# A change to a kernel

A Trainium2 kernel in raw Bass. Each change is traced through the code before it is run; then its result is given, and at the end why.

## The inputs

From the reference program:

~~~python
D_MODEL = 1024
BATCH = 1
SEQ = 256
DEPTH = 2
MEM_LEN = 256
HEAD_DIM = 64
N_SELF_HEADS = 12
N_KV_HEADS_SWA = 3
N_CROSS_HEADS = 4
SWA_WINDOW = 128
BLOCK = 128
ROPE_THETA = 10000.0
D_FF = 3584
N_EXPERTS = 8
TOP_K = 2
RMS_EPS = 1e-6
N_MIXERS = 2
MAX_START = 4096
SELF_W = N_SELF_HEADS * HEAD_DIM
KV_W_SWA = N_KV_HEADS_SWA * HEAD_DIM
CROSS_W = N_CROSS_HEADS * HEAD_DIM
IN_W_SWA = SELF_W + 2 * KV_W_SWA + CROSS_W
IN_W_SB = 3 * SELF_W + CROSS_W
MIX_W = SELF_W + CROSS_W
kernel_name = "hybrid_swa_stickbreak_memx_moe"
_drawn_inputs = setup_inputs
def setup_inputs(seed: int = 0) -> dict:
    key = jax.random.key(seed)
    ks = jax.random.split(key, 32)
    f32 = jnp.float32
    def nrm(k, shape, fan_in):
        return jax.random.normal(k, shape, f32) * (fan_in ** -0.5)
    def gain(k):
        return 1.0 + 0.05 * jax.random.normal(k, (D_MODEL,), f32)
    x = jax.random.normal(ks[0], (BATCH, SEQ, D_MODEL), f32)
    mem = jax.random.normal(ks[1], (BATCH, MEM_LEN, D_MODEL), f32)
    start = jax.random.randint(ks[2], (BATCH, 1), 0, MAX_START, dtype=jnp.int32)
    positions = start + jnp.arange(SEQ, dtype=jnp.int32)[None, :]
    return {
        "x": x,
        "mem": mem,
        "positions": positions,
        "l0_attn_pre_g": gain(ks[3]),
        "l0_mem_g": gain(ks[4]),
        "l0_w_in": nrm(ks[5], (D_MODEL, IN_W_SWA), D_MODEL),
        "l0_w_mem_kv": nrm(ks[6], (D_MODEL, 2 * CROSS_W), D_MODEL),
        "l0_sinks": 0.5 * jax.random.normal(ks[7], (N_SELF_HEADS,), f32),
        "l0_w_out": nrm(ks[8], (MIX_W, D_MODEL), MIX_W),
        "l0_attn_post_g": gain(ks[9]),
        "l0_ffn_pre_g": gain(ks[10]),
        "l0_w_gate": nrm(ks[11], (D_MODEL, D_FF), D_MODEL),
        "l0_w_up": nrm(ks[12], (D_MODEL, D_FF), D_MODEL),
        "l0_w_down": nrm(ks[13], (D_FF, D_MODEL), D_FF),
        "l0_ffn_post_g": gain(ks[14]),
        "l1_attn_pre_g": gain(ks[15]),
        "l1_mem_g": gain(ks[16]),
        "l1_w_in": nrm(ks[17], (D_MODEL, IN_W_SB), D_MODEL),
        "l1_w_mem_kv": nrm(ks[18], (D_MODEL, 2 * CROSS_W), D_MODEL),
        "l1_w_out": nrm(ks[19], (MIX_W, D_MODEL), MIX_W),
        "l1_attn_post_g": gain(ks[20]),
        "l1_ffn_pre_g": gain(ks[21]),
        "l1_w_router": nrm(ks[22], (D_MODEL, N_EXPERTS), D_MODEL),
        "l1_w_gate": nrm(ks[23], (N_EXPERTS, D_MODEL, D_FF), D_MODEL),
        "l1_w_up": nrm(ks[24], (N_EXPERTS, D_MODEL, D_FF), D_MODEL),
        "l1_w_down": nrm(ks[25], (N_EXPERTS, D_FF, D_MODEL), D_FF),
        "l1_ffn_post_g": gain(ks[26]),
    }
def setup_inputs(seed=0):
    import zlib
    import numpy as np
    out = dict(_drawn_inputs(seed))
    spreads = {}
    factors = {'l1_mem_g': 8.0}
    for name, (base, spread) in spreads.items():
        noise = np.random.default_rng([zlib.crc32(name.encode()), seed]).standard_normal(out[name].shape)
        drawn = base * np.exp(spread * noise) if base else spread * noise
        out[name] = __import__('jax').numpy.asarray(drawn.astype(out[name].dtype))
    for name, factor in factors.items():
        out[name] = (out[name] * factor).astype(out[name].dtype)
    return out
~~~

## The kernel

This version passes the check below. Parts that the changes do not touch are left out, as marked.

~~~python
from contextlib import ExitStack
import concourse.bass as bass
from concourse import mybir
P = 128
D = 1024
KD = D // P
S = 256
NT = S // P
HD = 64
NH = 12
NKV = 3
NC = 4
# ... lines 13 to 16 left out
NB = FF // FB
CB = FB // P
NE = 8
CAP = P
MAX_JOBS = NE + NE // 2 - 1
NJ = MAX_JOBS + 1
SLOTS = 2 * S
# ... lines 24 to 27 left out
PW = KD * FB // 2
RAW = 6
CUT = 3
NPC = 6 * NB
CUT1 = 15
CUT0 = 8
BASE1 = CUT0 + NPC
# ... lines 35 to 54 left out
NORMS = ["l0_mem_g", "l0_attn_pre_g", "l0_attn_post_g", "l0_ffn_pre_g", "l1_mem_g", "l0_ffn_post_g",
         "l1_attn_pre_g", "l1_attn_post_g", "l1_ffn_pre_g", "l1_ffn_post_g"]
MEM0, PRE0, POST0, FPRE0, MEM1, FPOST0, PRE1, POST1, FPRE1, FPOST1 = range(len(NORMS))
NORM_ORDER = [(MEM0, 0), (MEM0, 1), (PRE0, 0), (PRE0, 1), (POST0, 0), (FPRE0, 0), (POST0, 1), (FPRE0, 1),
              (MEM1, 0), (MEM1, 1), (FPOST0, 0), (PRE1, 0), (FPOST0, 1), (PRE1, 1),
              (POST1, 0), (POST1, 1), (FPRE1, 0), (FPRE1, 1), (FPOST1, 0), (FPOST1, 1)]
NORM_COUNT = {x: n + 1 for n, x in enumerate(NORM_ORDER)}
NG = 2
PAIRS = (4, 5, 0, 1, 2, 3)
# ... lines 64 to 69 stand in the diff
    def __init__(self, filled, drained):
        self.filled, self.drained = filled, drained
        self.count = [0] * len(filled)
        self.at = {}
    def fill(self, label, bank, j=0):
        n = self.count[bank]
# ... lines 76 to 78 left out
    def full(self, label, j=0):
        bank, n = self.at[label]
        return self.filled[bank], n + j * TURN[bank]
    def empty(self, label, j=0):
        bank, n = self.at[label]
        return self.drained[bank], n + j * TURN[bank]
    def full_sem(self, label):
        return self.filled[self.at[label][0]]
    def empty_sem(self, label):
        return self.drained[self.at[label][0]]
def trunk(nc, t):
    with ExitStack() as ctx:
        def sb(name, shape, dt=F32):
            return ctx.enter_context(nc.sbuf_tensor(name, shape, dt))
        def sem(name):
            return ctx.enter_context(nc.semaphore(name))
        raw = sb("raw", [P, RAW, PW])
        w_hi = sb("w_hi", [P, CUT, PW], F32R)
        w_lo = sb("w_lo", [P, CUT, PW], F32R)
        x_hi = sb("x_hi", [P, KD, S], F32R)
        x_lo = sb("x_lo", [P, KD, S], F32R)
        h_hi = sb("h_hi", [P, 2, FB], F32R)
        h_lo = sb("h_lo", [P, 2, FB], F32R)
        hres = sb("hres", [P, NT, D])
# ... lines 103 to 107 left out
        gains = sb("gains", [P, NG, D])
        work = sb("work", [P, 5632])
        ident = sb("ident", [P, P])
# ... lines 111 to 118 left out
        before = work[:, P:2 * P]
# ... lines 120 to 131 left out
        rstd = sb("rstd", [P, len(NORMS), NT])
# ... lines 133 to 159 left out
        job_f = sb("job_f", [P, 4])
        job_i = sb("job_i", [P, 4], I32)
        entry = sb("entry", [P, NT, 2, 4], I32)
        blank = sb("blank", [P, NJ, 4], I32)
        table_in = blank
        goal_of = sb("goal_of", [P, NJ], I32)
# ... lines 166 to 171 stand in the diff
        memT = reg_a[:, :].rearrange("p (k s) -> p k s", k=KD)
        xT = reg_b[:, :].rearrange("p (k s) -> p k s", k=KD)
        probs = reg_a[:, :].rearrange("p (u b h k) -> p u b h k", u=2, b=2, h=2)
        probsT0 = reg_b[:, :].rearrange("p (u b h k q) -> p u b h k q", u=2, b=2, h=2, k=2)
        probsT1 = xn[:, :, :].rearrange("p u (b h k q) -> p u b h k q", b=2, h=2, k=2)
        rope_q = xn[:, 0, :].rearrange("p (u c) -> p u c", u=2)
# ... lines 178 to 181 left out
        qT = work[:, 0:1536].rearrange("p (c s) -> p c s", c=6)
        kT = work[:, 1536:3072].rearrange("p (c s) -> p c s", c=6)
        v = work[:, 3072:4608].rearrange("p (t c) -> p t c", t=NT)
        kmT = work[:, 4608:5120].rearrange("p (c s) -> p c s", c=2)
        vm = work[:, 5120:5632].rearrange("p (t c) -> p t c", t=NT)
        qcT = mixT[:, 6:8, :]
        kdup = mixT[:, 0:3, :].rearrange("p k s -> p (k s)").rearrange("p (t g u c) -> p t g u c", t=NT, g=NKV, u=2)
        act0 = work[:, 0:1024].rearrange("p (t c) -> p t c", t=2)
        hid0 = work[:, 1024:3072].rearrange("p (u t c) -> p u t c", u=2, t=NT)
        act1 = act0
        hid1 = work[:, 1024:2048].rearrange("p (u c) -> p u c", u=2)
# ... lines 193 to 199 stand in the diff
        part0, part1 = xn, memb
        spare = reg_a[:, :].rearrange("p (t d) -> p t d", t=NT)
        xs = nc.dram_tensor("xs", (S, D), F32, kind="Internal").ap()
        ys = nc.dram_tensor("ys", (SLOTS + P, D), F32, kind="Internal").ap()
        table = nc.dram_tensor("table", (NJ * P, 4), I32, kind="Internal").ap()
        def unit(u, layer, i, tt):
# ... lines 206 to 212 left out
        def bank(b, lo=0, hi=512):
            return psum[:, b, lo:hi]
        filled = [sem(f"bank{b}_filled") for b in range(8)]
        drained = [sem(f"bank{b}_drained") for b in range(8)]
        raw_full = [sem(f"raw{s}_full") for s in range(RAW)]
        hi_ok = sem("hi_ok")
        lo_ok = sem("lo_ok")
        used = sem("used")
        part_hi = sem("part_hi")
        x_in, mem_in = [[sem(f"{name}{tt}_in") for tt in range(NT)] for name in ("x", "mem")]
        small_in = sem("small_in")
        first_x_gain_in = sem("first_x_gain_in")
        gain_in = [sem(f"gain{i}_in") for i in range(NG)]
        consts, ident_ok = sem("consts"), sem("ident_ok")
        summed, rstd_ok, scaled, added = sem("summed"), sem("rstd_ok"), sem("scaled"), sem("added")
        act_chain, dve_chain, pool_chain = sem("act_chain"), sem("dve_chain"), sem("pool_chain")
        angles, sines = sem("angles"), sem("sines")
        roped = sem("roped")
        max_ok, norm_ok = sem("max_ok"), sem("norm_ok")
        soft_a, soft_b, stick_a, stick_b = sem("soft_a"), sem("soft_b"), sem("stick_a"), sem("stick_b")
        silu_ok = sem("silu_ok")
        gap_ok, gexp_ok, chosen_ok, tables_ok = sem("gap_ok"), sem("gexp_ok"), sem("chosen_ok"), sem("tables_ok")
        pick_ok = sem("pick_ok")
        silu1_ok = sem("silu1_ok")
        stored = sem("stored")
        rows_out, blank_ok, entries_ok = sem("rows_out"), sem("blank_ok"), sem("entries_ok")
        moved, table_back, table_ok = sem("moved"), sem("table_back"), sem("table_ok")
# ... lines 240 to 246 stand in the diff
            w = w.rearrange("(k p) n -> p k n", p=P)
            return [w[:, 4 * half:4 * half + 4, lo:hi] for half in range(2)]
        def down_rows(w, b):
            w = w[b * FB:(b + 1) * FB, :].rearrange("(p c) n -> p c n", c=CB)
            return [w[:, 2 * half:2 * half + 2, :] for half in range(2)]
        pieces = []
# ... lines 253 to 255 left out
        place = {x: n for n, x in enumerate(pieces)}
        assert len(pieces) == NPC
# ... lines 258 to 262 left out
        for lo, hi in IN0:
            loads += cols(t["l0_w_in"], lo, hi)
        for lo in (0, 512):
            loads += cols(t["l0_w_out"], lo, lo + 512)
# ... lines 267 to 285 left out
        job_free = {}
# ... lines 287 to 291 left out
        def cut0_parts(i):
            lo, hi = CUT0_COLS[i]
            return [x[:, CUT0_SLOT[i], lo:hi] for x in (w_hi, w_lo)]
        def cut0_raw(i):
            lo, hi = CUT0_COLS[i]
# ... lines 297 to 313 left out
        def _(pe):
# ... lines 315 to 334 left out
            def turn(norm, tag, banks, tiles=range(NT), src=xn):
                for tt in tiles:
                    pe.wait_ge(scaled, NORM_COUNT[norm, tt])
# ... lines 338 to 345 left out
            def turned(tag, tt=None):
                for u in range(NT):
                    if tt in (None, u):
                        for hf in range(2):
                            pe.wait_ge(*bk.empty((tag, u, hf)))
            def memory_kv(layer, srcT, banks):
# ... lines 352 to 354 left out
                for half in range(2):
# ... lines 356 to 365 left out
                    for tt in range(NT):
                        for k in ks:
                            ins = pe.matmul(bank(banks[1], tt * 256, (tt + 1) * 256),
                                            srcT[:, k, tt * P:(tt + 1) * P], w.at(k, 256, 512),
                                            start=(tt == 0 and k == 0), stop=(k == KD - 1),
                                            skip_group_check=True)
# ... lines 372 to 380 left out
            def in_block(tag, banks, i, half):
# ... lines 382 to 393 left out
                if half == 0:
                    ins.then_inc(used, 1)
# ... lines 396 to 425 left out
            def scores(u, layer, i, tt, q, k, keys):
                lo, hi = keys
# ... lines 428 to 453 left out
            def weigh(u, i, nk, val, kt0, bb=None):
                bb = 6 + u % 2 if bb is None else bb
                begin(("o", u), bb)
                for b in range(2):
                    pe.wait_ge(*bk.empty(("pT", u, b)))
# ... lines 459 to 500 left out
            for label in (("qT", "a", 0), ("qT", "a", 1), ("kT", 0), ("kT", 1), ("in", "k", 0), ("in", "k", 1)):
                pe.wait_ge(*bk.empty(label))
            def unit_scores(unit):
                u, layer, i, tt, q, k, keys, val, kt0 = unit
                if (i, tt) == (1, 0):
                    for x in range(NT):
                        pe.wait_ge(*bk.empty(("qT", "b", x)))
                if (i, tt) == (NKV, 0):
                    for label in (("qcT", 0), ("kmT", 0), ("vm", 0)):
                        pe.wait_ge(*bk.empty(label))
# ... lines 511 to 528 left out
            for i in range(NKV):
                pe.wait_ge(*bk.empty(("o", UNITS0[NT * i][0])))
# ... lines 531 to 533 left out
            for i in range(NKV):
                pe.wait_ge(*bk.empty(("o", UNITS0[NT * i + 1][0])))
            mix_part(0, 1, {0: w[0]}, head_k, 2)
            weigh_unit(UNITS0[-1])
            pe.wait_ge(*bk.empty(("o", UNITS0[-2][0])))
            mix_part(0, 0, w, memory_k, 0)
            pe.wait_ge(*bk.empty(("o", UNITS0[-1][0])))
# ... lines 541 to 544 left out
            def gate_up(kind, b, tt, halves=range(2)):
# ... lines 546 to 549 left out
                for half in halves:
# ... lines 551 to 557 left out
                    if half == 0 and tt == NT - 1:
                        ins.then_inc(used, 1)
# ... lines 560 to 565 left out
            def turn_hidden(b, tt):
                pe.wait_ge(*bk.empty(("u0", b, tt)))
# ... lines 568 to 572 left out
            def down(b, tt):
# ... lines 574 to 576 left out
                pe.wait_ge(*bk.empty(("h0T", b, tt)))
                for half in range(2):
# ... lines 579 to 589 left out
                    if tt == NT - 1:
                        if b == NB - 1 and half == 1:
                            cut_free[m] = bk.full(("y0", tt, 1))
                        else:
                            ins.then_inc(used, 1)
# ... lines 595 to 670 left out
            def stick_scores(p):
                for b in range(2):
# ... lines 673 to 675 left out
                    pe.matmul(bank(bb, 0, 256), kT[r, p, 0:P], qT[r, p, :], start=True, stop=False,
                              skip_group_check=True)
# ... lines 678 to 703 left out
            def drained_all(*labels):
                for label in labels:
                    pe.wait_ge(*bk.empty(label))
# ... lines 707 to 765 left out
            ins.then_inc(used, 1)
# ... lines 767 to 773 left out
            ins.then_inc(used, 1)
# ... lines 775 to 830 left out
            n_jobs = pe.value_load(job_i[0:1, 3:4], min_val=NE, max_val=MAX_JOBS)
            for hf in range(2):
                pe.wait_ge(*bk.empty(("pre-gather", hf)))
            def expert_job(j, last):
                def jbegin(label, b):
                    pe.wait_ge(*bk.fill(label, b, j))
                def jcut(m, kind):
                    pe.wait_ge(lo_ok, NPC * j + (BASE + m + 1))
                    return cut_at(m, kind)
                def use(ins, m):
                    ins.then_inc(used, 1)
# ... lines 842 to 858 left out
                def expert_turn(b):
                    jbegin(("T", b), 7)
                    pe.wait_ge(*bk.empty(("u", b), j))
# ... lines 862 to 865 left out
                def expert_down(b, half):
# ... lines 867 to 869 left out
                    if half == 0:
                        pe.wait_ge(*bk.empty(("T", b), j))
# ... lines 872 to 885 left out
                def next_rows():
                    pe.wait_ge(rows_in, 16 * j + 16)
                    for hf in range(2):
                        jbegin(("gather", hf), 4 + hf)
                        for c in range(4):
                            k = 4 * hf + c
                            ins = pe.transpose(bank(4 + hf, c * P, (c + 1) * P), x_rows[:, k * P:(k + 1) * P],
                                               ident[:, :])
                        end(ins, ("gather", hf))
                for b in range(NB):
                    expert_rows("g", b)
                    if last and b == 0:
                        pe.wait_ge(pick_last_ok, 1)
                        begin(("pickT",), 6)
                        for tt in range(NT):
                            ins = pe.transpose(bank(6, tt * P, (tt + 1) * P), pick_last[:, tt, :], ident[:, :])
                        end(ins, ("pickT",))
# ... lines 903 to 905 left out
                    if b >= 1:
                        expert_down(b - 1, 0)
                        if b == NB - 1:
                            expert_turn(b)
                            if not last:
                                next_rows()
                        expert_down(b - 1, 1)
                expert_down(NB - 1, 0)
                expert_down(NB - 1, 1)
                if not last:
                    for hf in range(2):
# ... lines 917 to 929 stand in the diff
            assert tuple(bk.count[b] - base[b] for b in range(8)) == TURN
            assert n_used[0] - used_before == USED_TURN
            bk.count = list(base)
            n_used[0] = used_before
            expert_job(n_jobs - 1, True)
        @block.scalar
        def _(act):
# ... lines 937 to 941 left out
            def copy(label, out, src, scale=None):
                act.wait_ge(*bk.full(label))
                act.activation(out, src, ACT.Copy, scale=1.0 if scale is None else scale)\
                    .then_inc(bk.empty_sem(label), 1)
            def square_sum(norm, tt, out, src):
                act.activation(out, src, ACT.Square, accum_out=ssq[:, norm, tt:tt + 1]).then_inc(summed, 1)
# ... lines 948 to 952 left out
            def exps(u, i, layer, nk):
                K = nk * P
                if u >= 2 and u != UNITS1[0][0] and u != UNITS1[1][0]:
                    for b in range(2):
                        act.wait_ge(*bk.full(("pT", u - 2, b)))
# ... lines 958 to 960 left out
                for b in range(2):
# ... lines 962 to 966 left out
                    ins.then_inc(bk.empty_sem(("s", u, b)), 1)
# ... lines 968 to 992 left out
            def raise_part(label, out, src, j=0):
                act.wait_ge(*bk.full(label, j))
                act.activation(out, src, ACT.Copy).then_inc(part_hi, 1)
            def cut_high(m, n, round_no, free):
# ... lines 997 to 999 left out
                act.activation(w_hi[:, m % CUT, :], raw[:, n % RAW, :], ACT.Copy).then_inc(hi_ok, 1)
# ... lines 1001 to 1003 left out
            def cut_high_in(i):
                n = 2 + i
                act.wait_ge(raw_full[n % RAW], 16 * (n // RAW + 1))
                if i >= CUT:
                    act.wait_ge(*cut0_free[(0, 1, 2, 3, 3)[i - CUT]])
                act.activation(cut0_parts(i)[0], cut0_raw(i), ACT.Copy).then_inc(hi_ok, 1)
# ... lines 1010 to 1018 left out
            for tt in range(NT):
                act.wait_ge(x_in[tt], 16)
                act.wait_ge(*bk.full(("mem0T", tt, 1)))
# ... lines 1022 to 1050 left out
            def post_norm(norm, tt, labels, out):
                for hf in range(2):
                    act.wait_ge(*bk.full(labels + (tt, hf)))
                at = bk.at[labels + (tt, 0)][0]
                square_sum(norm, tt, out[:, tt, :], psum[:, at:at + 2, :].rearrange("p a b -> p (a b)"))
            def pre_norm(norm, tt, n_added):
                act.wait_ge(added, n_added + tt + 1)
# ... lines 1058 to 1065 left out
            for tt in range(NT):
                act.wait_ge(*bk.full(("f0T", tt, 1)))
                square_sum(MEM1, tt, xn[:, tt, :], memb[:, tt, :])
            for i, (kind, b, half) in enumerate(pieces):
                tt = half
                if kind == "g":
                    label = ("g0", b, tt)
                    act.wait_ge(*bk.full(label))
                    if b >= 1:
                        act.wait_ge(*bk.empty(("u0", b - 1, tt)))
                    act.activation(act0[:, tt, :], bank(bk.at[label][0]), ACT.Silu)\
                        .then_inc(bk.empty_sem(label), 1)
# ... lines 1078 to 1085 left out
            def cut_high1st(i):
                n = cut1_load(i)
                act.wait_ge(raw_full[n % RAW], 16 * (n // RAW + 1))
                act.wait_ge(*(cut_free[NPC - CUT + i] if i < CUT else cut1_free[CUT1_AFTER[i]]))
                act.activation(cut1_parts(i)[0], raw[:, n % RAW, cut1_cols(i)], ACT.Copy).then_inc(hi_ok, 1)
# ... lines 1091 to 1103 left out
            def log_terms(*pairs):
                for p in pairs:
                    for b in range(2):
                        act.wait_ge(*bk.full(("z", p, b)))
                    if p in PAIR_BEFORE:
                        act.wait_ge(*bk.full(("zc", PAIR_BEFORE[p], 1)))
# ... lines 1110 to 1115 left out
            def stick_exp(p):
                for b in range(2):
                    act.wait_ge(*bk.full(("zc", p, b)))
                if p in PAIR_BEFORE:
                    act.wait_ge(*bk.full(("os", PAIR_BEFORE[p])))
                for b in range(2):
                    ins = act.activation(stick[:, p % 2, b, :], bank(2 * (p % 2) + b, 0, 384), ACT.Exp)
                    ins.then_inc(bk.empty_sem(("zc", p, b)), 1)
# ... lines 1124 to 1167 left out
            def cut_high1(j, m):
# ... lines 1169 to 1171 left out
                else:
                    last = job_free[i]
                    free = bk.full(last, j) if isinstance(last, tuple) else (used, last + USED_TURN * j)
                cut_high(m, m, (16 * NPC // RAW) * j + 16 * (PRE // RAW + m // RAW + 1), free)
            cut_high1(0, 0)
            post_norm(POST1, 0, ("mix", 1), spare)
            post_norm(POST1, 1, ("mix", 1), spare)
# ... lines 1179 to 1182 left out
            for m in range(1, CUT):
# ... lines 1184 to 1192 left out
            n_jobs = act.value_load(job_i[0:1, 3:4], min_val=NE, max_val=MAX_JOBS)
            def expert_job(j, last):
                def full(label):
                    act.wait_ge(*bk.full(label, j))
                for i, (kind, b, half) in enumerate(pieces):
                    if (kind, half) == ("g", 1):
                        full(("g", b))
                        act.activation(act1[:, b % 2, :], bank(bk.at["g", b][0]), ACT.Silu)\
                            .then_inc(bk.empty_sem(("g", b)), 1)
                        if b >= 1:
                            raise_part(("T", b - 1), h_hi[:, (b - 1) % 2, :], bank(7), j)
# ... lines 1204 to 1214 stand in the diff
                        act.activation(y_sb[:, 0:512], bank(0), ACT.Copy, scale=gate_of[:, bass.ds(j, 1)])\
                            .then_inc(bk.empty_sem(("y", 0)), 1)
                    if not last or i + CUT < NPC:
                        cut_high1(j, i + CUT)
            with act.Fori(0, n_jobs - 1) as j:
# ... lines 1220 to 1227 stand in the diff
            def link(ins):
                links[0] += 1
                ins.then_inc(dve_chain, 1)
                dve.wait_ge(dve_chain, links[0])
            def copy(label, out, src, scale=None):
                dve.wait_ge(*bk.full(label))
                ins = dve.tensor_copy(out, src) if scale is None else \
                    dve.tensor_scalar(out, src, scale, None, ALU.mult)
                ins.then_inc(bk.empty_sem(label), 1)
            def inverse_rms(norm, tt):
                dve.wait_ge(rstd_ok, NORM_COUNT[norm, tt])
            def gain_here(norm, tt):
                if tt == 0 and norm == PRE0:
                    dve.wait_ge(first_x_gain_in, 16)
                elif tt == 0:
                    dve.wait_ge(gain_in[norm % NG], 16 * (norm // NG + (norm % NG != PRE0)))
            def scale_rows(norm, tt, out, src):
                gain_here(norm, tt)
                inverse_rms(norm, tt)
                ins = dve.scalar_tensor_tensor(out=out, in0=src, scalar=rstd[:, norm, tt:tt + 1],
                                               in1=gains[:, norm % NG, :], op0=ALU.mult, op1=ALU.mult)
                ins.then_inc(scaled, 1)
                dve.wait_ge(scaled, NORM_COUNT[norm, tt])
# ... lines 1251 to 1255 left out
            def add_normed(norm, tt, out, src):
                dve.tensor_tensor(out[:, tt, :], src, gains[:, norm % NG, :], ALU.mult).then_inc(scaled, 1)
                dve.wait_ge(scaled, NORM_COUNT[norm, tt])
                inverse_rms(norm, tt)
                dve.scalar_tensor_tensor(out=hres[:, tt, :], in0=out[:, tt, :], scalar=rstd[:, norm, tt:tt + 1],
                                         in1=hres[:, tt, :], op0=ALU.mult, op1=ALU.add).then_inc(added, 1)
            def post_norm(norm, tt, labels, out):
                at = bk.at[labels + (tt, 0)][0]
                gain_here(norm, tt)
                dve.wait_ge(summed, NORM_COUNT[norm, tt])
                add_normed(norm, tt, out, psum[:, at:at + 2, :].rearrange("p a b -> p (a b)"))
                for hf in range(2):
                    dve.sem_inc(bk.empty_sem(labels + (tt, hf)), 1)
            def pre_norm(norm, tt, src):
                scale_rows(norm, tt, xn[:, tt, :], src[:, tt, :])
            def row_max(u, layer, i, tt, nk):
                K = nk * P
                for b in range(2):
                    dve.wait_ge(*bk.full(("s", u, b)))
# ... lines 1275 to 1281 left out
                else:
                    dve.tensor_scalar(nmax[:, u, :], nmax[:, u, :], -SCALE, None, ALU.mult).then_inc(max_ok, 1)
            def normalise(u, layer, i, nk):
                for b in range(2):
                    dve.wait_ge(*bk.empty(("s", u, b)))
# ... lines 1287 to 1311 left out
            def lower_part(label, out, src, high, j=None):
                n_part[0] += 1
                dve.wait_ge(part_hi, n_part[0] if j is None else n_part[0] + 9 * j)
                dve.tensor_tensor(out, src, high.bitcast(F32), ALU.subtract).then_inc(bk.empty_sem(label), 1)
            def cut_rest(m, n, count):
                dve.wait_ge(hi_ok, count)
                dve.tensor_tensor(w_lo[:, m % CUT, :], raw[:, n % RAW, :],
                                  w_hi[:, m % CUT, :].bitcast(F32), ALU.subtract).then_inc(lo_ok, 1)
            def lower_turned(tag, tt):
                for hf in range(2):
                    label = (tag, tt, hf)
                    part = (slice(None), slice(4 * hf, 4 * hf + 4), slice(tt * P, (tt + 1) * P))
                    lower_part(label, x_lo[part], bank(bk.at[label][0]).rearrange("p (c s) -> p c s", c=4),
                               x_hi[part])
            def cut_rest_in(i):
                dve.wait_ge(hi_ok, i + 1)
                hi, lo = cut0_parts(i)
                dve.tensor_tensor(lo, cut0_raw(i), hi.bitcast(F32), ALU.subtract).then_inc(lo_ok, 1)
# ... lines 1330 to 1363 left out
            for n, (tag, tt) in enumerate(ROPE):
# ... lines 1365 to 1370 left out
                dve.wait_ge(*bk.full(label))
# ... lines 1372 to 1378 left out
                ins.then_inc(bk.empty_sem(label), 1)
                dve.wait_ge(*bk.empty(label))
                if tag == "b":
                    dve.wait_ge(*bk.full(("qT", "a", tt)))
# ... lines 1383 to 1408 left out
            for i, (kind, b, half) in enumerate(pieces):
# ... lines 1410 to 1415 left out
                if kind == "u":
                    label = ("u0", b, tt)
                    dve.wait_ge(*bk.empty(("g0", b, tt)))
                    dve.wait_ge(*bk.full(label))
                    dve.tensor_tensor(hid0[:, b % 2, tt, :].rearrange("p (c q) -> p q c", c=CB),
                                      act0[:, tt, :].rearrange("p (q c) -> p q c", c=CB),
                                      bank(bk.at[label][0]).rearrange("p (q c) -> p q c", c=CB),
                                      ALU.mult).then_inc(bk.empty_sem(label), 1)
# ... lines 1424 to 1426 left out
            def cut_rest1st(i):
                n = cut1_load(i)
                dve.wait_ge(hi_ok, BASE1 + i + 1)
                hi, lo = cut1_parts(i)
                dve.tensor_tensor(lo, raw[:, n % RAW, cut1_cols(i)], hi.bitcast(F32), ALU.subtract).then_inc(lo_ok, 1)
# ... lines 1432 to 1442 left out
            def softplus(p):
                x = soft[:, p % 2, :, :]
                dve.wait_ge(soft_a, PAIR_COUNT[p])
                for b in range(2):
                    dve.scalar_tensor_tensor(out=x[:, b, :], in0=bank(2 * (p % 2) + b, 0, 384), scalar=0.0,
                                             in1=x[:, b, :], op0=ALU.max, op1=ALU.add)\
                        .then_inc(bk.empty_sem(("z", p, b)), 1)
                for b in range(2):
                    dve.wait_ge(*bk.empty(("z", p, b)))
# ... lines 1452 to 1457 left out
            def stick_clear(p):
                for b in range(2):
                    dve.wait_ge(*bk.empty(("zc", p, b)))
                clear(stick[:, p % 2, :, :]).then_inc(stick_b, 1)
            def mix_low(u, tt):
                part = [x[:, 1, :].rearrange("p (c s) -> p c s", c=2)[:, :, tt * P:(tt + 1) * P]
# ... lines 1464 to 1466 left out
            def stick_low(p):
                hi, lo = mix1(p, slice(0, S))
# ... lines 1469 to 1519 left out
            dve.wait_ge(*bk.full(("logits",)))
            dve.tensor_copy(logits[:, :, :], bank(0, 0, NT * NE).rearrange("p (t e) -> p t e", t=NT))\
                .then_inc(bk.empty_sem(("logits",)), 1)
            dve.wait_ge(*bk.empty(("logits",)))
# ... lines 1524 to 1540 left out
            dve.wait_ge(*bk.full(("rank",)))
            dve.tensor_copy(over[:, 0, :], bank(5, 2 * NE, 3 * NE))
            dve.scalar_tensor_tensor(out=rank[:, :, :], in0=bank(5, 0, NT * NE).rearrange("p (t e) -> p t e", t=NT),
                                     scalar=1.0, in1=chosen[:, :, :], op0=ALU.add, op1=ALU.mult)\
                .then_inc(bk.empty_sem(("rank",)), 1)
            dve.wait_ge(*bk.empty(("rank",)))
# ... lines 1547 to 1563 left out
            def gathered(label, hf, j=None):
                part = (slice(None), slice(4 * hf, 4 * hf + 4), slice(None))
# ... lines 1566 to 1593 left out
            link(dve.tensor_scalar(last_f[:, :], job_f[:, 3:4], -1.0, -float(CAP), ALU.add, ALU.mult))
            link(dve.tensor_scalar(row_f[:, :, :], row_f[:, :, :], last_f[:, 0:1], None, ALU.add))
# ... lines 1596 to 1598 left out
            for tt in range(NT):
                ins = dve.scalar_tensor_tensor(out=pick_last[:, tt, :], in0=iota_s[:, :], scalar=row_f[:, tt, 1:2],
                                               in1=pick_last[:, tt, :], op0=ALU.is_equal, op1=ALU.add)
            ins.then_inc(pick_last_ok, 1)
            dve.wait_ge(tables_ok, 1)
            n_jobs = dve.value_load(job_i[0:1, 3:4], min_val=NE, max_val=MAX_JOBS)
            parts_before = n_part[0]
            def expert_job(j, last):
                def full(label):
                    dve.wait_ge(*bk.full(label, j))
                for i, (kind, b, half) in enumerate(pieces):
                    if (kind, half) == ("g", 1) and b >= 1:
                        lower_part(("T", b - 1), h_lo[:, (b - 1) % 2, :], bank(7), h_hi[:, (b - 1) % 2, :], j)
                    if (kind, half) == ("u", 1):
                        dve.wait_ge(*bk.empty(("g", b), j))
                        full(("u", b))
                        dve.tensor_tensor(hid1[:, b % 2, :].rearrange("p (c q) -> p q c", c=CB),
                                          act1[:, b % 2, :].rearrange("p (q c) -> p q c", c=CB),
                                          bank(bk.at["u", b][0]).rearrange("p (q c) -> p q c", c=CB),
                                          ALU.mult).then_inc(bk.empty_sem(("u", b)), 1)
                    if (kind, b, half) == ("d", NB - 2, 0):
                        lower_part(("T", NB - 1), h_lo[:, (NB - 1) % 2, :], bank(7), h_hi[:, (NB - 1) % 2, :], j)
# ... lines 1621 to 1632 stand in the diff
                        dve.tensor_scalar(y_sb[:, 512:1024], bank(1), gate_of[:, bass.ds(j, 1)], None, ALU.mult)\
                            .then_inc(bk.empty_sem(("y", 1)), 1)
                    if not last or i + CUT < NPC:
                        cut_rest(i + CUT, i + CUT, NPC * j + (BASE + i + CUT + 1))
            with dve.Fori(0, n_jobs - 1) as j:
# ... lines 1638 to 1654 stand in the diff
            def link(ins):
                links[0] += 1
                ins.then_inc(pool_chain, 1)
                pool.wait_ge(pool_chain, links[0])
            def load_gain(n):
                g = t[NORMS[n]].rearrange("(a d) -> a d", a=1).to_broadcast((P, D))
                pool.dma_start(gains[:, n % NG, :], g).then_inc(gain_in[n % NG], 16)
            load_gain(MEM0)
            def where(m, lo, cmp, fill, step, ch):
                x = m[:, lo:lo + P]
                return pool.affine_select(out=x, in_=x, compare_op=cmp, fill=fill, base=0, pattern=[[step, P]],
                                          channel_multiplier=ch)
            def inverse_rms(norm, tt):
                x = rstd[:, norm, tt:tt + 1]
                pool.wait_ge(summed, NORM_COUNT[norm, tt])
                link(pool.tensor_scalar(x, ssq[:, norm, tt:tt + 1], 1.0 / D, EPS, ALU.mult, ALU.add))
                pool.tensor_tensor(x, x, mhalf[:, 0:1], ALU.pow).then_inc(rstd_ok, 1)
            pool.memset(mhalf[:, :], -0.5)
            link(pool.memset(ident[:, :], 0.0))
            where(ident, 0, ALU.not_equal, 1.0, -1, 1).then_inc(ident_ok, 1)
            for tt in range(NT):
                inverse_rms(MEM0, tt)
# ... lines 1677 to 1702 left out
            def expert_rows():
                pool.wait_ge(blank_ok, 16)
                pool.wait_ge(entries_ok, 1)
                for tt in range(NT):
                    for c in range(2):
                        pool.indirect_dma_start(
                            out=table, out_offset=bass.IndirectOffsetOnAxis(ap=row_i[:, tt, c:c + 1], axis=0),
# ... lines 1710 to 1715 left out
                link(pool.tensor_copy(gate_of[:, :].unsqueeze(2), table_in[:, :, 2:3].bitcast(F32)))
                pool.sem_inc(table_ok, 1)
                pool.wait_ge(rows_out, 16 * NT)
                pool.wait_ge(tables_ok, 1)
                n_jobs = pool.value_load(job_i[0:1, 3:4], min_val=NE, max_val=MAX_JOBS)
                pool.wait_ge(cleared, 16 * (SLOTS // P))
                with pool.Fori(0, n_jobs - 1) as j:
                    pool.wait_ge(*bk.full(("gather", 1), j - 1))
                    pool.tensor_copy(take_i[:, :], token_of[:, bass.ds(j + 1, 1)]).then_inc(index_ok, 1)
                    pool.wait_ge(index_ok, 2 * j + 1)
                    pool.tensor_tensor(idle[:, 0:1], mhalf[:, :], mhalf[:, :], ALU.add)
                    pool.indirect_dma_start(
                        out=x_rows, out_offset=None, in_=xs,
                        in_offset=bass.IndirectOffsetOnAxis(ap=take_i[:, 0:1], axis=0)).then_inc(rows_in, 16)
                    pool.wait_ge(moved, 16 * j + TABLED)
                    pool.tensor_copy(give_i[:, :], goal_of[:, bass.ds(j, 1)]).then_inc(index_ok, 1)
                    pool.wait_ge(index_ok, 2 * j + 2)
                    for hf in range(2):
                        pool.wait_ge(*bk.empty(("y", hf), j))
                    pool.tensor_tensor(idle[:, 1:2], mhalf[:, :], mhalf[:, :], ALU.add)
# ... lines 1736 to 1741 stand in the diff
                if tt == NT - 1 and norm + NG < len(NORMS) and norm != POST1:
                    pool.wait_ge(scaled, NORM_COUNT[norm, tt])
                    load_gain(norm + NG)
                if (norm, tt) == (FPRE1, NT - 1):
                    for u in range(NT):
                        pool.wait_ge(scaled, NORM_COUNT[norm, u])
                        pool.dma_start(xs[u * P:(u + 1) * P, :], xn[:, u, :]).then_inc(rows_out, 16)
                    load_gain(POST1 + NG)
                    expert_rows()
        @block.sync
        def _(sp):
            for tt in range(NT):
                sp.dma_start(memb[:, tt, :], t["mem"][0, tt * P:(tt + 1) * P, :]).then_inc(mem_in[tt], 16)
            def load(n, src):
                _, c, w = src.shape
                sp.dma_start(raw_at(n, c, w), src).then_inc(raw_full[n % RAW], 16)
            def clear_rows():
                sp.wait_ge(zeros_ok, 1)
                for q in range(SLOTS // P):
                    sp.dma_start(ys[q * P:(q + 1) * P, :], zeros).then_inc(cleared, 16)
            for m in range(NPC):
# ... lines 1763 to 1767 left out
            for n, src in enumerate(loads[:2]):
                load(n, src)
            for tt in range(NT):
                sp.dma_start(hres[:, tt, :], t["x"][0, tt * P:(tt + 1) * P, :]).then_inc(x_in[tt], 16)
# ... lines 1772 to 1775 left out
            with nc.allow_non_contiguous_dma(reason="256 positions and 12 sinks"):
                sp.dma_start(pos_i[:, :], t["positions"].rearrange("a (t p) -> p (a t)", p=P)).then_inc(small_in, 16)
                sp.dma_start(sinks[:, :], t["l0_sinks"].rearrange("(a h) -> a h", a=1).to_broadcast((P, NH)))\
                    .then_inc(small_in, 16)
                sp.dma_start(wr[:, :, :], t["l1_w_router"].rearrange("(k p) e -> p k e", p=P)).then_inc(small_in, 16)
            clear_rows()
            for n, src in enumerate(loads[RAW:], RAW):
                sp.wait_ge(*free_after[n - RAW])
                load(n, src)
            def expert_load(e, m, free):
                kind, b, half = pieces[m]
                sp.wait_ge(*free)
                if (kind, b, half) == ("d", 0, 0):
                    sp.sem_inc(sp_step, 1)
                if kind == "d":
                    w = t["l1_w_down"][bass.ds(e, 1), b * FB:(b + 1) * FB, :]
                    src = w.rearrange("e (p c) n -> p (e c) n", c=CB)[:, 2 * half:2 * half + 2, :]
                else:
                    w = t["l1_w_gate" if kind == "g" else "l1_w_up"]
                    src = w[bass.ds(e, 1), 4 * half * P:4 * (half + 1) * P, b * FB:(b + 1) * FB]\
                        .rearrange("e (k p) n -> p (e k) n", p=P)
                load(m, src)
            def cut_of(j, m):
                return lo_ok, NPC * j + (BASE + m - RAW + 1)
            for m in range(RAW):
                expert_load(0, m, free_after[PRE + m - RAW])
            with sp.Fori(0, NE - 1) as j:
                for m in range(RAW, NPC):
                    expert_load(j, m, cut_of(j, m))
                for m in range(RAW):
                    expert_load(j + 1, m, cut_of(j, NPC + m))
            for m in range(RAW, NPC):
                expert_load(NE - 1, m, cut_of(NE - 1, m))
            sp.wait_ge(tables_ok, 1)
            n_jobs = sp.value_load(job_i[0:1, 3:4], min_val=NE, max_val=MAX_JOBS)
            with sp.If(n_jobs > NE):
                with sp.Fori(NE, n_jobs) as j:
                    e = sp.value_load(job_i[0:1, bass.ds(j - NE, 1)], min_val=0, max_val=NE - 1)
                    for m in range(NPC):
# ... lines 1815 to 1826 stand in the diff
        "l1_w_router", "l1_w_gate", "l1_w_up", "l1_w_down", "l1_ffn_post_g"]
def kernel(**inputs):
    import numpy as np
    import concourse.bacc as bacc
    from concourse.bass_utils import run_bass_kernel_spmd
    nc = bacc.Bacc("TRN2", target_bir_lowering=False, num_devices=1)
# ... lines 1833 to 1837 left out
    t["out"] = nc.dram_tensor("out", (1, S, D), F32, kind="ExternalOutput").ap()
# ... lines 1839 to 1841 left out
~~~

## The check

Each version is built for the chip and then run in the instruction-level simulator with its race detector on. The run must end, and the outputs must be finite and agree with the reference within bounds. A version can fail by a data race, a semaphore race, a deadlock, NaN or inf, wrong values, a read of memory that it has not written, or a refusal by the build. The simulator fills memory that was never written with NaN and refuses most reads of bytes that still belong to an earlier tile.

## Change 1, to the kernel above

~~~diff
--- before.py
+++ after.py
@@ -64,6 +64,7 @@
 PAIR_COUNT = {p: n + 1 for n, p in enumerate(PAIRS)}
 PAIR_BEFORE = {p: PAIRS[n - 2] for n, p in enumerate(PAIRS) if n >= 2}
 MIX1 = (6, 4)
+STORES = (((0, D),), ((0, D // 2), (D // 2, D)))
 TURN = (1, 1, 4, 4, 4, 4, 0, 7)
 USED_TURN = 27
 class Banks:
@@ -166,6 +167,7 @@
         token_of = nmax[:, 0:3, :].rearrange("p a b -> p (a b)").bitcast(I32)
         gate_of = recip[:, 0:3, :].rearrange("p a b -> p (a b)")
         idle = sb("idle", [P, 2])
+        gate_last = sb("gate_last", [P, 1])
         take_i = sb("take_i", [P, 1], I32)
         give_i = sb("give_i", [P, 1], I32)
         psum = ctx.enter_context(nc.psum_tensor("psum", [P, 8, 512], F32))
@@ -193,7 +195,11 @@
         pick = work[:, 2560:2816].rearrange("p (t s) -> p t s", t=NT)
         x_rows = work[:, 3072:4096]
         pick_last = work[:, 2816:3072].rearrange("p (t s) -> p t s", t=NT)
-        pickT = work[:, 2048:2304].rearrange("p (t s) -> p t s", t=NT)
+        pickT = x_hi[:, 0:2, P:2 * P]
+        ident_r = x_hi[:, 2, P:2 * P]
+        y_parts = [x[:, 4:8, :].rearrange("p k s -> p (k s)") for x in (x_hi, x_lo)]
+        whole_parts = [x[:, 0, :].rearrange("p (t d) -> p t d", t=NT) for x in (w_hi, w_lo)]
+        last_free = NPC - CUT
         zeros = mixT[:, 0:4, :].rearrange("p k s -> p (k s)")
         picked_hi, picked_lo = x_hi[:, :, 0:CAP], x_lo[:, :, 0:CAP]
         y_sb = work[:, 4096:5120]
@@ -240,7 +246,9 @@
         rows_in, index_ok = sem("rows_in"), sem("index_ok")
         zeros_ok, cleared, pick_last_ok = sem("zeros_ok"), sem("cleared"), sem("pick_last_ok")
         parts_in = [sem(f"parts{tt}_in") for tt in range(NT)]
-        whole = sem("whole")
+        whole_in = [sem(f"whole{tt}_in") for tt in range(NT)]
+        gate_ok = sem("gate_ok")
+        whole_hi, whole_lo, y_hi_ok = sem("whole_hi"), sem("whole_lo"), sem("y_hi_ok")
         sp_step = sem("sp_step")
         bk = Banks(filled, drained)
         def cols(w, lo, hi):
@@ -917,13 +925,21 @@
                         pe.wait_ge(*bk.empty(("gather", hf), j))
                     return
                 pe.wait_ge(*bk.empty(("pickT",)))
-                for hf in range(2):
-                    pe.wait_ge(*bk.empty(("y", hf), j))
                 for tt in range(NT):
+                    pe.wait_ge(whole_lo, tt + 1)
                     for hf in range(2):
                         jbegin(("back", tt, hf), 2 + 2 * tt + hf)
-                        ins = pe.matmul(bank(2 + 2 * tt + hf), pickT[:, tt, :], y_sb[:, hf * 512:(hf + 1) * 512],
-                                        start=True, stop=True)
+                        for n, x in enumerate(whole_parts):
+                            pe.matmul(bank(2 + 2 * tt + hf), ident_r, x[:, tt, hf * 512:(hf + 1) * 512],
+                                      start=(n == 0), stop=False, skip_group_check=True)
+                    for hf in range(2):
+                        cs = slice(hf * 512, (hf + 1) * 512)
+                        pe.wait_ge(y_hi_ok, hf + 1)
+                        pe.matmul(bank(2 + 2 * tt + hf), pickT[:, tt, :], y_parts[0][:, cs],
+                                  start=False, stop=False, skip_group_check=True)
+                        pe.wait_ge(*bk.empty(("y", hf), j))
+                        ins = pe.matmul(bank(2 + 2 * tt + hf), pickT[:, tt, :], y_parts[1][:, cs],
+                                        start=False, stop=True, skip_group_check=True)
                         end(ins, ("back", tt, hf))
             with pe.Fori(0, n_jobs - 1) as j:
                 expert_job(j, False)
@@ -1204,11 +1220,25 @@
                     if (kind, b, half) == ("d", NB - 2, 0):
                         raise_part(("T", NB - 1), h_hi[:, (NB - 1) % 2, :], bank(7), j)
                     if last and (kind, b, half) == ("d", 0, 0):
+                        act.activation(ident_r, ident[:, :], ACT.Copy)
+                        act.wait_ge(table_ok, 1)
+                        act.activation(gate_last[:, :], gate_of[:, bass.ds(j, 1)], ACT.Copy).then_inc(gate_ok, 1)
                         copy(("pickT",), pickT, bank(6, 0, 256).rearrange("p (t s) -> p t s", t=NT))
                     if (kind, b, half) == ("d", NB - 2, 1) and not last:
                         for hf in range(2):
                             gathered(("gather", hf), hf, j)
-                    if i == NPC - 1:
+                    if last and i == NPC - 2:
+                        act.wait_ge(used, job_free[last_free] + USED_TURN * j)
+                        for tt in range(NT):
+                            act.wait_ge(whole_in[tt], 16)
+                            act.activation(whole_parts[0][:, tt, :], part0[:, tt, :], ACT.Copy).then_inc(whole_hi, 1)
+                    if last and i == NPC - 1:
+                        for hf in range(2):
+                            full(("y", hf))
+                            act.wait_ge(gate_ok, 1)
+                            act.activation(y_parts[0][:, hf * 512:(hf + 1) * 512], bank(hf), ACT.Copy,
+                                           scale=gate_last[:, 0:1]).then_inc(y_hi_ok, 1)
+                    elif i == NPC - 1:
                         act.wait_ge(table_ok, 1)
                         act.wait_ge(moved, 16 * j + TABLED)
                         full(("y", 0))
@@ -1220,8 +1250,10 @@
                 expert_job(j, False)
             expert_job(n_jobs - 1, True)
             for tt in range(NT):
-                act.wait_ge(whole, NT + tt + 1)
-                square_sum(FPOST1, tt, spare[:, tt, :], part0[:, tt, :])
+                for hf in range(2):
+                    act.wait_ge(*bk.full(("back", tt, hf), n_jobs - 1))
+                square_sum(FPOST1, tt, spare[:, tt, :],
+                           psum[:, 2 + 2 * tt:4 + 2 * tt, :].rearrange("p a b -> p (a b)"))
         @block.vector
         def _(dve):
             links = [0]
@@ -1621,12 +1653,21 @@
                     if (kind, b, half) == ("d", NB - 2, 1) and not last:
                         for hf in range(2):
                             gathered(("gather", hf), hf, j)
+                    if last and i == NPC - 2:
+                        for tt in range(NT):
+                            dve.wait_ge(whole_hi, tt + 1)
+                            dve.tensor_tensor(whole_parts[1][:, tt, :], part0[:, tt, :],
+                                              whole_parts[0][:, tt, :].bitcast(F32), ALU.subtract).then_inc(whole_lo, 1)
                     if last and i == NPC - 1:
-                        for tt in range(NT):
-                            dve.wait_ge(parts_in[tt], 32)
-                            dve.tensor_tensor(part0[:, tt, :], part0[:, tt, :], part1[:, tt, :], ALU.add)\
-                                .then_inc(whole, 1)
-                    if i == NPC - 1:
+                        dve.wait_ge(gate_ok, 1)
+                        for hf in range(2):
+                            cs = slice(hf * 512, (hf + 1) * 512)
+                            dve.wait_ge(y_hi_ok, hf + 1)
+                            dve.scalar_tensor_tensor(out=y_parts[1][:, cs], in0=bank(hf),
+                                                     scalar=gate_last[:, 0:1],
+                                                     in1=y_parts[0][:, cs].bitcast(F32), op0=ALU.mult,
+                                                     op1=ALU.subtract).then_inc(bk.empty_sem(("y", hf)), 1)
+                    elif i == NPC - 1:
                         dve.wait_ge(table_ok, 1)
                         dve.wait_ge(moved, 16 * j + TABLED)
                         full(("y", 1))
@@ -1638,17 +1679,17 @@
                 expert_job(j, False)
             n_part[0] = parts_before
             expert_job(n_jobs - 1, True)
-            for tt in range(NT):
-                dve.wait_ge(whole, tt + 1)
-                for hf in range(2):
-                    dve.wait_ge(*bk.full(("back", tt, hf), n_jobs - 1))
-                dve.tensor_tensor(part0[:, tt, :], part0[:, tt, :],
-                                  psum[:, 2 + 2 * tt:4 + 2 * tt, :].rearrange("p a b -> p (a b)"), ALU.add)\
-                    .then_inc(whole, 1)
-            for tt in range(NT):
-                gain_here(FPOST1, tt)
-                dve.wait_ge(whole, NT + tt + 1)
-                add_normed(FPOST1, tt, part1, part0[:, tt, :])
+            gain_here(FPOST1, 0)
+            for tt in range(NT):
+                dve.wait_ge(summed, NORM_COUNT[FPOST1, tt])
+                dve.tensor_tensor(part1[:, tt, :], psum[:, 2 + 2 * tt:4 + 2 * tt, :].rearrange("p a b -> p (a b)"),
+                                  gains[:, FPOST1 % NG, :], ALU.mult).then_inc(scaled, 1)
+                dve.wait_ge(scaled, NORM_COUNT[FPOST1, tt])
+                inverse_rms(FPOST1, tt)
+                for lo, hi in STORES[tt]:
+                    dve.scalar_tensor_tensor(out=hres[:, tt, lo:hi], in0=part1[:, tt, lo:hi],
+                                             scalar=rstd[:, FPOST1, tt:tt + 1], in1=hres[:, tt, lo:hi],
+                                             op0=ALU.mult, op1=ALU.add).then_inc(added, 1)
         @block.gpsimd
         def _(pool):
             links = [0]
@@ -1736,6 +1777,10 @@
                     pool.indirect_dma_start(
                         out=ys, out_offset=bass.IndirectOffsetOnAxis(ap=give_i[:, 0:1], axis=0),
                         in_=y_sb, in_offset=None).then_inc(moved, 16)
+                for tt in range(NT):
+                    pool.wait_ge(parts_in[tt], 16)
+                    pool.dma_start(part0[:, tt, :], ys[S + tt * P:S + (tt + 1) * P, :], accum_op=ALU.add)\
+                        .then_inc(whole_in[tt], 16)
             for norm, tt in NORM_ORDER:
                 if norm != MEM0:
                     inverse_rms(norm, tt)
@@ -1815,12 +1860,14 @@
                         expert_load(e, m, cut_of(j, m))
             sp.wait_ge(moved, 16 * (n_jobs - 1) + TABLED)
             for tt in range(NT):
-                for c, part in enumerate((part0, part1)):
-                    sp.dma_start(part[:, tt, :], ys[c * S + tt * P:c * S + (tt + 1) * P, :]).then_inc(parts_in[tt], 16)
-            for tt in range(NT):
-                sp.wait_ge(added, 6 + tt + 1)
-                sp.dma_start(t["out"][0, tt * P:(tt + 1) * P, :], hres[:, tt, :]).then_inc(stored, 16)
-            sp.wait_ge(stored, 16 * NT)
+                sp.dma_start(part0[:, tt, :], ys[tt * P:(tt + 1) * P, :]).then_inc(parts_in[tt], 16)
+            n_stored = 0
+            for tt in range(NT):
+                for lo, hi in STORES[tt]:
+                    n_stored += 1
+                    sp.wait_ge(added, 6 + n_stored)
+                    sp.dma_start(t["out"][0, tt * P:(tt + 1) * P, lo:hi], hres[:, tt, lo:hi]).then_inc(stored, 16)
+            sp.wait_ge(stored, 16 * n_stored)
 _INS = ["x", "mem", "positions", "l0_attn_pre_g", "l0_mem_g", "l0_w_in", "l0_w_mem_kv", "l0_sinks", "l0_w_out",
         "l0_attn_post_g", "l0_ffn_pre_g", "l0_w_gate", "l0_w_up", "l0_w_down", "l0_ffn_post_g",
         "l1_attn_pre_g", "l1_mem_g", "l1_w_in", "l1_w_mem_kv", "l1_w_out", "l1_attn_post_g", "l1_ffn_pre_g",
~~~

### Trace

1. Hunks in order.
 - `STORES`: one store for tile 0, two halves for tile 1.
 - `gate_last` [P,1] is a new SBUF tensor of 4 bytes a partition.
 - `pickT` moves from `work` to `x_hi[:, 0:2, P:2 * P]`; `ident_r` is `x_hi[:, 2, P:2 * P]`; `y_parts` is k 4..7 of `x_hi`/`x_lo`; `whole_parts` is slot 0 of `w_hi`/`w_lo`; `last_free = NPC - CUT`.
 - Semaphores: `whole` goes; `whole_in` (2), `gate_ok`, `whole_hi`, `whole_lo`, `y_hi_ok` come.
 - PE tail: banks 2..5 accumulate identity times whole, then pickT times y, in two parts each.
 - ACT: makes `ident_r`, `gate_last`, the high parts of whole and y; square sums read PSUM.
 - DVE: low parts of whole and y, then a rewritten final norm.
 - Pool: two accumulating DMAs into `part0`.
 - SP: loads only `part0`, and makes three output stores.

2. Sizes. `whole_parts` splits PW into NT rows, and these are indexed to 1024, so PW = 2048 fits FB = 512: PW = 8*512//2 = 2048. D_FF = 3584 gives NB = 7, NPC = 42. `last_free` = 39 and 39 % 3 = 0, so the last occupant of slot 0 is piece 39. Pieces 40 and 41 sit in slots 1 and 2.

3. Is `job_free[39]` an integer, as `job_free[last_free] + USED_TURN * j` needs? The lines that fill `job_free` are left out. The printed uses show integers and tuples. USED_TURN = 27 fits 7 gate halves, 7 up halves and 13 of 14 down pieces, leaving the final down piece to be freed by the `("y", ...)` label. Piece 39 comes before `NPC - 2`; it is a down piece, not the last, and counted by `used`. Existing code uses the same expression `last + USED_TURN * j` for pieces of job j. The index is consistent.

4. Can slot 0 be overwritten while matmuls read it? ACT waits on that `used` value before writing `whole_parts[0]`; PE increments `used` at a matmul, and the Trainium skill (tensor engine page) states that matmuls complete in program order. DVE's write of `w_lo` waits `whole_hi`, hence follows. Cuts in the last job stop at `i + CUT < NPC`, i = 38, piece 41, so nothing rewrites slot 0 at i = 40 or 41.

5. Who writes `part0`? SP waits `moved` >= 16*(n_jobs-1)+TABLED, so every scatter of jobs 0..n_jobs-2 has landed. Its load increments `parts_in[tt]` by 16. Pool waits 16, then accumulates `ys[S + ...]` and increments `whole_in[tt]` by 16. The DMA page warns that an accumulate beside another write of the same bytes loses data; the `parts_in` wait is the full count. Accumulate is allowed only on GpSimd's queue, and this is Pool. ACT waits `whole_in[tt]`; DVE reads `part0` after `whole_hi`. Rows of the last job hold zeros from `clear_rows`: Pool waits `cleared` before its scatters, and SP follows through `moved`. The old `xn` contents left through `rows_out`, which Pool waits for before its loop. Ordered.

6. Does the last job deadlock? ACT at i = 40 waits piece 39 and `whole_in`. PE reaches `expert_down(5, 1)` after `expert_turn(6)`, which needs only DVE's `("u", 6)`; the T parts for b = 6 are taken at ("d", 5, 0), i = 38, before ACT blocks. SP's last loads need cuts made up to i = 32. Pool's loop ends with j = n_jobs-2, needing only y of that job. Pool then waits SP, which waits only `moved`. No cycle. PE runs both final downs without needing ACT at 40, then waits `whole_lo`. That is fed.

7. Do the new `x_hi`/`x_lo` places clash with the picked rows? Picked uses columns 0:128 of every k; `pickT` and `ident_r` use columns 128:256 of k = 0, 1 and 2. These are disjoint exactly, though interleaved in address. Full-width uses of `x_hi` precede the jobs, and ACT has since waited on later PE results. `y_parts` does cover columns 0:128 of k = 4..7: are gate and up matmuls finished? ACT writes only after `full(("y", hf))`, and the y groups end after the b = 6 gate and up matmuls. DVE's write follows `y_hi_ok`. `y_parts` (k 4..7) does not touch k 0..2.

8. `ident_r` has no increment of its own. It precedes `gate_last` and the `("pickT",)` copy on ACT, a strict FIFO queue; PE waits `empty(("pickT",))`, after a later ACT instruction. `ident` itself was transposed with by PE earlier, and ACT has followed those transposes. Issue order alone would be weak evidence in general, but PE's wait on the later `("pickT",)` copy and the FIFO queue make an overtaking write implausible. A small doubt stays with the detector's model.

9. Gate. ACT waits `table_ok` before reading `gate_of`; `gate_ok` is waited by ACT (its own read after write) and DVE. Dropping the last-job `moved` wait is sound: it guarded `y_sb`, which is no longer written there. The `y` arithmetic is high = round(y*gate), low = (y*gate) - high, with one PSUM input and SBUF operands starting at partition 0: legal.

10. PSUM. DVE reads bank hf only after `y_hi_ok` >= hf + 1, after ACT's read. ACT on bank 1 with DVE on bank 0 are different banks. DVE alone now increments both `("y", hf)` drains once, keeping the totals; earlier jobs' ACT increments on bank 0 precede through PE's wait for the y fill. Banks 2..5: `jbegin` waits the last gate/up drain, one fill per label as before. Each bank's first matmul has `start=True` and the other three accumulate; groups never share a bank. `end` sits on the last y-low matmul.

11. Tail. ACT waits both halves of `back`, reads banks 2-3 or 4-5, and increments `summed`. DVE waits `summed` before reading the same banks, so these reads never collide; ACT on tile 1 uses other banks than DVE on tile 0. `scaled` rises once per tile as `NORM_COUNT` requires, and `gain_here` needs 16*4 = 64 on `gain_in[1]`: loads of norms 3, 5, 7, 9, four of them. Pool's accumulates come before its FPOST1 `inverse_rms` and do not wait on it.

12. Stores. `added` stands at 6 after POST0, FPOST0 and POST1. DVE adds 1 for tile 0 and 2 for tile 1: 7, 8, 9. SP waits 7, 8, 9 in the same order, and finally `stored` 48 = 16*3. Correct.

13. Operands. All tail matmuls pair F32R with F32R, written by ACT or DVE into F32R tensors; 512 columns fit a bank. 0/1 matrices are exact, and high plus low keeps the accuracy used elsewhere in the kernel. About five more semaphores remain below the 256 on the core, of which some are reserved.

14. No fault follows from the printed lines. The riskiest access is ACT's write of `whole_parts[0]` over weight slot 0, closed by `act.wait_ge(used, job_free[last_free] + USED_TURN * j)`; the next is `y_parts` over the picked rows, closed by `full(("y", hf))`. Remaining doubt lies in the omitted `job_free` lines and the unincremented `ident_r`. The forecast is a pass.

Verdict before the run: it passes the check (chance of passing: 85 in 100).

### Result

The version passed the check. It also gave the right result on a Trainium2 chip.

## Why change 1 passed

A near version failed with a data race:

~~~text
PsumBankConflict: PSUM bank conflict (core 0): Activation READ(psum) and the earlier DVE READ(psum) both use PSUM bank 2, partitions 0-31, and nothing orders them: the earlier instruction is DVE instruction #848 and engine Activation is only synchronized with DVE instructions through #847.
Prior Instruction I-6948 : DVE TensorTensor wait:S[bank3_filled]>=R[DVE_tmp_6944] out=[dt.float32@memb_set:[[2048, 128], [1, 1024]]] in=[dt.float32@psum_set+1024:[[4096, 128], [1, 1024]], dt.float32@gains_set+1024:[[2048, 128], [1, 1024]]] op=AluOpType.mult  update:S[scaled]++1
[cut]
~~~

From that version to this one:

~~~diff
--- before.py
+++ after.py
@@ -1682,9 +1682,7 @@
             gain_here(FPOST1, 0)
             for tt in range(NT):
-                for hf in range(2):
-                    dve.wait_ge(*bk.full(("back", tt, hf), n_jobs - 1))
+                dve.wait_ge(summed, NORM_COUNT[FPOST1, tt])
                 dve.tensor_tensor(part1[:, tt, :], psum[:, 2 + 2 * tt:4 + 2 * tt, :].rearrange("p a b -> p (a b)"),
                                   gains[:, FPOST1 % NG, :], ALU.mult).then_inc(scaled, 1)
-            for tt in range(NT):
                 dve.wait_ge(scaled, NORM_COUNT[FPOST1, tt])
                 inverse_rms(FPOST1, tt)
~~~

The place that could most easily break is the final norm, where ScalarE and VectorE both read banks 2 and 3 (tile 0) and 4 and 5 (tile 1). ACT runs `square_sum(FPOST1, tt, ...)` over `psum[:, 2 + 2 * tt:4 + 2 * tt, :]`, and DVE multiplies the same banks by the gain. The passing version puts `dve.wait_ge(summed, NORM_COUNT[FPOST1, tt])` before DVE's read. `square_sum` increments `summed` on the ACT instruction that reads the banks, so DVE's read comes after it.

The near version had DVE wait only on `bk.full(("back", tt, hf), n_jobs - 1)`, as ACT also does. Both readers were then released by the same matmuls, with nothing between them. The message names ACT READ and DVE READ on bank 2, with the DVE instruction a TensorTensor `mult` waiting on `bank3_filled` and updating `scaled`: that is this line at tt = 0.

The rule is on the PSUM page: two engines must not access one bank and quadrant at once, "reads against reads included". In the final norm, the kernel before the change kept ACT off these banks: its square sum read `part0`, and only DVE's add read them.

The accumulating DMA is likewise held by `pool.wait_ge(parts_in[tt], 16)`, and the overwritten weight slot by `act.wait_ge(used, ...)`.

The trace in hindsight. The forecast was right. Step 11 decided it: it quoted the `summed` wait and saw that it keeps the two readers of banks 2 to 5 apart, which is what the near version lacked. Step 14 nevertheless ranked the weight slot and `y_parts` as riskiest and left this pair out.

Its counts recheck: 27 = 7 + 7 + 13, piece 39 in slot 0, 64 for the gain, 7 to 9 for `added`, 48 for `stored`.

Step 3 rested on the left-out `job_free` lines, and step 8 left a doubt over `ident_r`, which has no increment. The passing run settles both for the simulator, and the chip gave the right result too.

To carry over. When a change makes ScalarE read PSUM banks that VectorE also reads, check that one engine's read is ordered after the other's, for instance by a wait on a semaphore the other's read increments; a shared wait on the producing matmul does not separate two readers.
